# A change to a kernel

A Trainium2 kernel in raw Bass. Each change is traced through the code before it is run; then its result is given, and at the end why.

## The inputs

From the reference program:

~~~python
D_MODEL = 1024
BATCH = 1
SEQ = 512
DEPTH = 1
HEAD_DIM = 64
SB_WIDTH = D_MODEL // 2
N_HEADS_SB = SB_WIDTH // HEAD_DIM
DSA_WIDTH = D_MODEL // 2
N_HEADS_DSA = DSA_WIDTH // HEAD_DIM
KV_DIM = HEAD_DIM
IDX_HEADS = 8
IDX_DIM = 64
INDEX_TOPK_MAX = 256
BLOCK_Q = 128
REL_BUCKETS = 32
REL_MAX_DIST = 128
N_EXPERTS = 16
N_GROUPS = 4
EXPERTS_PER_GROUP = N_EXPERTS // N_GROUPS
TOP_K = 2
D_EXPERT = D_MODEL // 2
N_MOD = 6
EPS = 1e-6
IN_SIZES = [SB_WIDTH, SB_WIDTH, SB_WIDTH,
            DSA_WIDTH, KV_DIM, KV_DIM,
            IDX_HEADS * IDX_DIM, IDX_DIM, IDX_HEADS,
            D_MODEL, D_MODEL]
N_IN = int(sum(IN_SIZES))
IN_OFFSETS = [int(o) for o in np.cumsum(IN_SIZES)[:-1]]
kernel_name = "hybrid_stickbreak_dsa_grouped_moe_adaln"
_drawn_inputs = setup_inputs
def setup_inputs(seed: int = 0) -> dict:
    key = jax.random.key(seed)
    ks = jax.random.split(key, 20)
    f32 = jnp.float32
    nrm = lambda k, shape, s: jax.random.normal(k, shape, f32) * s
    return {
        "x": nrm(ks[0], (BATCH, SEQ, D_MODEL), 1.0),
        "c": nrm(ks[1], (BATCH, D_MODEL), 1.0),
        "w_ada": nrm(ks[2], (DEPTH, D_MODEL, N_MOD * D_MODEL), 0.5 * D_MODEL ** -0.5),
        "b_ada": nrm(ks[3], (DEPTH, N_MOD * D_MODEL), 0.02),
        "norm1_g": 1.0 + nrm(ks[4], (DEPTH, D_MODEL), 0.02),
        "w_in": nrm(ks[5], (DEPTH, D_MODEL, N_IN), D_MODEL ** -0.5),
        "q_norm_g": 1.0 + nrm(ks[6], (DEPTH, HEAD_DIM), 0.02),
        "k_norm_g": 1.0 + nrm(ks[7], (DEPTH, KV_DIM), 0.02),
        "rel_bias": nrm(ks[8], (REL_BUCKETS, N_HEADS_DSA), 0.5),
        "w_o_a": nrm(ks[9], (DEPTH, SB_WIDTH, D_MODEL), SB_WIDTH ** -0.5),
        "w_o_b": nrm(ks[10], (DEPTH, DSA_WIDTH, D_MODEL), DSA_WIDTH ** -0.5),
        "w_out": nrm(ks[11], (DEPTH, D_MODEL, D_MODEL), D_MODEL ** -0.5),
        "norm2_g": 1.0 + nrm(ks[12], (DEPTH, D_MODEL), 0.02),
        "router_w": nrm(ks[13], (D_MODEL, N_EXPERTS), D_MODEL ** -0.5),
        "router_b": nrm(ks[14], (N_EXPERTS,), 0.01),
        "w_gate": nrm(ks[15], (DEPTH, N_EXPERTS, D_MODEL, D_EXPERT), D_MODEL ** -0.5),
        "w_up": nrm(ks[16], (DEPTH, N_EXPERTS, D_MODEL, D_EXPERT), D_MODEL ** -0.5),
        "w_down": nrm(ks[17], (DEPTH, N_EXPERTS, D_EXPERT, D_MODEL), D_EXPERT ** -0.5),
    }
def setup_inputs(seed=0):
    import zlib
    import numpy as np
    out = dict(_drawn_inputs(seed))
    spreads = {}
    factors = {'norm1_g': 5.329,
     'q_norm_g': 8.0,
     'k_norm_g': 8.0,
     'rel_bias': 3.441,
     'norm2_g': 3.106,
     'router_b': 3.045}
    for name, (base, spread) in spreads.items():
        noise = np.random.default_rng([zlib.crc32(name.encode()), seed]).standard_normal(out[name].shape)
        drawn = base * np.exp(spread * noise) if base else spread * noise
        out[name] = __import__('jax').numpy.asarray(drawn.astype(out[name].dtype))
    for name, factor in factors.items():
        out[name] = (out[name] * factor).astype(out[name].dtype)
    return out
~~~

## The kernel

This version passes the check below. Parts that the changes do not touch are left out, as marked.

~~~python
from contextlib import ExitStack
import numpy as np
import concourse.bass as bass
from concourse import mybir
F32 = mybir.dt.float32
F32R = mybir.dt.float32r
BF16 = mybir.dt.bfloat16
I32 = mybir.dt.int32
ALU = mybir.AluOpType
ACT = mybir.ActivationFunctionType
AX = mybir.AxisListType
P = 128
D = 1024
S = 512
KD = D // P
NT = S // P
# ... lines 17 to 20 left out
N_EXP = 16
GROUPS = 4
EPG = N_EXP // GROUPS
# ... lines 24 to 32 left out
PASSES = S // P
# ... lines 34 to 39 left out
C_GB = C_GA + D
RAW = 4
# ... lines 42 to 48 stand in the diff
    exact = BUCKETS // 2
    f = np.maximum(dist, 1).astype(np.float32)
# ... lines 51 to 54 left out
def hybrid_layer(nc, x, c, w_ada, b_ada, norm1_g, w_in, q_norm_g, k_norm_g, rel_bias, w_o_a, w_o_b,
# ... lines 56 to 60 left out
    def at(name, shape, dt, kb):
        assert BASE + kb * 1024 + int(np.prod(shape[1:])) * (2 if dt == BF16 else 4) <= 229368
        return nc.alloc_sbuf_tensor_at(name, [P] + shape, dt, offset=BASE + int(kb * 1024))
    raw = [at(f"raw{i}", [CH], F32, 8 * i) for i in range(RAW)]
    w_hi = [at(f"w_hi{i}", [CH], F32R, 32 + 16 * i) for i in range(SPL)]
    w_lo = [at(f"w_lo{i}", [CH], F32R, 40 + 16 * i) for i in range(SPL)]
# ... lines 67 to 70 left out
    xres = at("xres", [NT, D], F32, 112)
# ... lines 72 to 113 left out
    g2row = at("g2row", [D], F32, 152)
    h2T = at("h2T", [KD, S], F32, 182)
    NG = NT * GROUPS
    r_gt = at("r_gt", [NG, EPG, EPG], F32, 132)
    r_ge = at("r_ge", [NG, EPG, EPG], F32, 133)
    r_top = at("r_top", [NG, EPG], F32, 134)
    r_pr = at("r_pr", [NG, EPG], F32, 134.5)
# ... lines 121 to 143 stand in the diff
        n = int(np.prod(shape)) * (2 if dt == BF16 else 4)
        small[0] = kb + (n + 31) // 32 * 32 / 1024
        return at(name, shape, dt, kb)
    ident = tiny("ident", [P])
    ones = tiny("ones", [P])
    negones = tiny("negones", [P])
    negtri = tiny("negtri", [P])
    before = tiny("before", [P])
# ... lines 152 to 154 left out
    iota = tiny("iota", [P])
# ... lines 156 to 158 left out
    rw = tiny("rw", [KD, N_EXP])
    rb = tiny("rb", [N_EXP])
    epsc = tiny("epsc", [1])
    wi = tiny("wi", [NT, HEADS])
    st = tiny("st", [NT, 10])
    m8 = [tiny(f"m8_{i}", [8]) for i in range(2)]
    nmax = tiny("nmax", [4])
# ... lines 166 to 171 stand in the diff
            return ctx.enter_context(nc.semaphore(name))
        wk = w_in[0].rearrange("(c k p) n -> c p k n", k=4, p=P)
        def cols(buf, n0, n1, nk=4):
            return buf[:, :].rearrange("p (k n) -> p k n", k=nk)[:, :, n0:n1]
        chunks = []
        def add_w(name, pieces, nk=4):
            chunks.append((name, nk, pieces))
# ... lines 179 to 211 left out
        N_RAW = len(chunks)
# ... lines 213 to 220 left out
        N_W = len(w_of)
        slot_count, fill = [0] * RAW, []
# ... lines 223 to 225 left out
        raw_in = [sem(f"raw_in{i}") for i in range(RAW)]
        chunk_split = sem("chunk_split")
        hi_ready = sem("hi_ready")
        w_used = sem("w_used")
        ld_x, ld_c, ld_rows, ld_small, ld_rel = (sem(n) for n in ("ld_x", "ld_c", "ld_rows", "ld_small", "ld_rel"))
        ld_toepA, ld_toepB, ld_x2, ld_g1, ld_r2, ld_g2 = (
# ... lines 232 to 234 left out
        st_bias, st_mod, st_out = sem("st_bias"), sem("st_mod"), sem("st_out")
        const_ready = sem("const_ready")
# ... lines 237 to 241 left out
        seg_ready = sem("seg_ready")
# ... lines 243 to 245 left out
        z_ps, z_soft, sp_ready, s_ps, a_ready = (
            sem(n) for n in ("z_ps", "z_soft", "sp_ready", "s_ps", "a_ready"))
        oa_ps, oa_hi, oa_sp = sem("oa_ps"), sem("oa_hi"), sem("oa_sp")
        side_ps, side_sb = sem("side_ps"), sem("side_sb")
        score_ok, score_cut = sem("score_ok"), sem("score_cut")
        mask_ready = sem("mask_ready")
        l_ps, l_sb, p_exp, p_norm, pT_ps, pT_sb = (
            sem(n) for n in ("l_ps", "l_sb", "p_exp", "p_norm", "pT_ps", "pT_sb"))
        ob_ps, ob_hi, ob_sp = sem("ob_ps"), sem("ob_hi"), sem("ob_sp")
        merged_ok, m_hi, m_sp = sem("merged_ok"), sem("m_hi"), sem("m_sp")
        x1_ready, h2_ss, h2_sd, h2_rows, h2_hiR, h2_sp = (
            sem(n) for n in ("x1_ready", "h2_ss", "h2_sd", "h2_rows", "h2_hi_ready", "h2_split"))
        h2T_ps, h2T_sb, r_ps, r_exp, r_sel, pos_ps, route_ok = (
            sem(n) for n in ("h2T_ps", "h2T_sb", "router_ps", "router_exp", "route_sel", "pos_ps", "route_ok"))
        r_lg = sem("router_logits")
# ... lines 261 to 271 stand in the diff
            SEGS += [(f"ga{half}", 0, True), (f"oa{half}", 1, True), (f"gb{half}", 0, True), (f"ob{half}", 1, True)]
        SEGS += [("wo0", 0, False), ("wo1", 1, False)]
        seg_at = {name: n for n, (name, _, _) in enumerate(SEGS)}
        def seg_done(name, m):
            return 4 * seg_at[name] + m + 1
# ... lines 277 to 281 left out
        used, n_used = [], 0
# ... lines 283 to 289 left out
        N_USED = n_used
        STEPS = [(h, i) for h in range(HEADS) for i in range(NT - 1, -1, -1)]
        OFF = [sum(S - P * j for j in range(i)) for i in range(NT)]
# ... lines 293 to 302 left out
        def _(sp):
            sp.dma_start(c_col[:, :], c[0].rearrange("(k p) -> p k", p=P),
                         allow_slow_non_contiguous=True).then_inc(ld_c, 16)
            def load(n):
                if n >= RAW:
                    sp.wait_ge(chunk_split, n - RAW + 1)
                name, nk, pieces = chunks[n]
                for a, b, src in pieces:
                    sp.dma_start(cols(raw[n % RAW], a, b, nk), src).then_inc(raw_in[n % RAW], 16)
            for n in range(3):
                load(n)
            sp.dma_start(xres[:, :, :], x[0].rearrange("(t p) d -> p t d", p=P)).then_inc(ld_x, 16)
# ... lines 315 to 347 stand in the diff
            def link(ins):
                n_chain[0] += 1
                ins.then_inc(pool_chain, 1)
                pool.wait_ge(pool_chain, n_chain[0])
            def tri(t, fill, op, base, cm, step):
                link(pool.affine_select(out=t[:, :], in_=t[:, :], compare_op=op, fill=fill, base=base,
                                        pattern=[[step, P]], channel_multiplier=cm))
            link(pool.memset(acc[:, :], 0.0))
            pool.dma_start(acc[0:1, :], b_ada[:, 0:2 * D]).then_inc(ld_bada, 16)
# ... lines 357 to 371 left out
            tri(neg_ge, 0.0, ALU.is_ge, 0, 1, -1)
            link(pool.memset(neg_gt[:, :], BIG_NEG))
# ... lines 374 to 379 stand in the diff
            pool.dma_start(rw[:, :, :], router_w.rearrange("(k p) e -> p k e", p=P)).then_inc(ld_small, 16)
# ... lines 381 to 384 left out
            pool.dma_start(toep_r[:, :, :], bass.AP(tensor=bias_d.tensor, offset=0,
# ... lines 386 to 388 left out
            for part in (1, 2):
                pool.wait_ge(seg_ready, seg_done(f"ada{part - 1}", 3))
                link(pool.memset(acc[:, :], 0.0))
                pool.dma_start(acc[0:1, :], b_ada[:, part * 2 * D:(part + 1) * 2 * D]).then_inc(ld_bada, 16)
# ... lines 393 to 397 left out
            for i in range(1, NT):
                pool.wait_ge(score_ok, HEADS * i)
                cut = score[(i - 1) % 2][:, P * i:P * i + P]
                pool.affine_select(out=cut, in_=cut, compare_op=ALU.is_ge, fill=FUTURE, base=0,
                                   pattern=[[-1, P]], channel_multiplier=1).then_inc(score_cut, 1)
# ... lines 403 to 410 left out
            pool.dma_start(xres[:, :, :], x[0].rearrange("(t p) d -> p t d", p=P)).then_inc(ld_x2, 16)
            pool.dma_start(gate1[:, :], mod_d[0][:, 0:D].partition_broadcast(P).rearrange("p a d -> p (a d)")).then_inc(ld_g1, 16)
# ... lines 413 to 420 stand in the diff
                pe.wait_ge(chunk_split, n + 1)
            def three(o, a, b, start, stop):
                pe.matmul(o, a[0], b[1], start=start, stop=False)
                pe.matmul(o, a[1], b[0], start=False, stop=False)
                return pe.matmul(o, a[0], b[0], start=False, stop=stop)
            def wpart(w, k, n0, n1):
                s_ = w % SPL
                return (w_hi[s_][:, 512 * k + n0:512 * k + n1], w_lo[s_][:, 512 * k + n0:512 * k + n1])
            def seg(name, X):
# ... lines 430 to 433 left out
                for ci, n in enumerate(raws):
                    split_ready(n)
                    for m in range(4):
                        for k in range(4):
                            kk = 4 * ci + k
# ... lines 439 to 577 left out
            def turn(u):
# ... lines 579 to 650 left out
            def gather(X, units):
                for u in units:
                    if u == 0:
                        pe.wait_ge(sel_ready, X + 2)
                    if not isinstance(X, int) or X > 0 or u >= 2:
                        pe.wait_ge(hg_sp, 2 * X + u - 1)
                    for kk in (2 * u, 2 * u + 1):
                        for tt in range(NT):
                            for n, part in enumerate((h2_hi, h2_lo)):
                                last = pe.matmul(ps[2 + u % 2][:, 2 * P * (kk % 2):2 * P * (kk % 2) + 2 * P],
# ... lines 661 to 766 stand in the diff
        def _(act):
            n_chain = [0]
            def link(ins):
                n_chain[0] += 1
                ins.then_inc(act_chain, 1)
                act.wait_ge(act_chain, n_chain[0])
            def high(n):
                w = w_of[n]
                act.wait_ge(raw_in[n % RAW], fill[n])
                if w >= SPL:
                    kind, value = used[w - SPL]
                    act.wait_ge(seg_ready if kind == "seg" else w_used, value)
                nk = 4
# ... lines 780 to 963 left out
            def rows_high(tt):
                act.wait_ge(h2_rows, tt + 1)
                if tt == 2:
                    act.wait_ge(seg_ready, seg_done("wo1", 3))
                act.activation(h2_hi[:, tt, :], h2f[tt][:, :], ACT.Copy).then_inc(h2_hiR, 1)
            def rows_turned(tt):
                for g in range(2):
                    n = 2 * tt + g
                    act.wait_ge(h2T_ps, n + 1)
                    act.activation(h2T[:, 4 * g:4 * g + 4, P * tt:P * tt + P],
                                   ps[n % 4][:, :].rearrange("p (k s) -> p k s", k=4), ACT.Copy).then_inc(h2T_sb, 1)
            mean_square(0)
            mean_square(1)
            for tt in range(NT):
                rows_high(tt)
                if tt + 2 < NT:
                    mean_square(tt + 2)
# ... lines 981 to 1076 stand in the diff
            with act.If(more > 0):
                with act.Fori(1, PASSES) as p:
                    expert_pass(p * N_EXP)
                act.nop()
        @block.vector
        def _(dve):
            n_chain = [0]
            def link(ins):
                n_chain[0] += 1
                ins.then_inc(dve_chain, 1)
                dve.wait_ge(dve_chain, n_chain[0])
# ... lines 1088 to 1162 left out
            def softplus(n):
                h, i = STEPS[n]
                w = S - P * i
                s_ = spb[h % 2][:, OFF[i]:OFF[i] + w]
# ... lines 1167 to 1314 left out
                norm2(tt)
            for tt in range(NT):
# ... lines 1317 to 1329 stand in the diff
                                   rb[:, :].unsqueeze(1).broadcast_to([P, NT, N_EXP]), ALU.add))
            dve.tensor_reduce(nmax[:, 0:NT], lg, AX.X, ALU.max, negate=True).then_inc(r_lg, 1)
            dve.wait_ge(r_exp, NT)
            link(dve.reciprocal(rsum[:, 0:NT], rsum[:, 0:NT]))
            link(dve.tensor_tensor(lg, lg, rsum[:, 0:NT].unsqueeze(2).broadcast_to([P, NT, N_EXP]), ALU.mult))
            pr = comb[:, :, :].rearrange("p t (g e) -> p (t g) e", g=GROUPS)
# ... lines 1336 to 1351 left out
            bestb = best.unsqueeze(2).broadcast_to([P, NG, EPG])
            dve.tensor_tensor(pr, r_top[:, :, :], bestb, ALU.mult).then_inc(r_sel, 1)
            link(dve.tensor_tensor(r_pr[:, :, :], r_pr[:, :, :], bestb, ALU.mult))
# ... lines 1355 to 1468 stand in the diff
    import concourse.bacc as bacc
# ... lines 1470 to 1473 left out
    args = [nc.dram_tensor(n, a.shape, mybir.dt.from_np(a.dtype), kind="ExternalInput").ap() for n, a in arrays.items()]
# ... lines 1475 to 1478 left out
~~~

## The check

Each version is built for the chip and then run in the instruction-level simulator with its race detector on. The run must end, and the outputs must be finite and agree with the reference within bounds. A version can fail by a data race, a semaphore race, a deadlock, NaN or inf, wrong values, a read of memory that it has not written, or a refusal by the build. The simulator fills memory that was never written with NaN and refuses most reads of bytes that still belong to an earlier tile.

## Change 1, to the kernel above

~~~diff
--- before.py
+++ after.py
@@ -42,7 +42,7 @@
 SPL = 3
 CH = 2048
 EC = 6
-E_RAW = 3
+E_RAW = 6
 E_SPL = 4
 def bucket_onehot():
     dist = np.maximum(S - 1 - np.arange(BIAS_LEN), 0)
@@ -121,23 +121,21 @@
     r_gs = at("r_gs", [NT, GROUPS], F32, 135)
     r_best = at("r_best", [NT, GROUPS], F32, 135.25)
     r_tot = at("r_tot", [NT], F32, 135.5)
-    yacc = at("yacc", [NT, D], F32, 128)
     hgT_hi = at("hgT_hi", [2, KD, P], F32R, 144)
     hgT_lo = at("hgT_lo", [2, KD, P], F32R, 152)
-    ye_hi = [at("ye_hi0", [D], F32R, 160), at("ye_hi1", [D], F32R, 186)]
-    ye_lo = [at("ye_lo0", [D], F32R, 164), at("ye_lo1", [D], F32R, 190)]
+    ys = [at(f"ys{i}", [D], F32, 160 + 4 * i) for i in range(2)]
     sel = at("sel", [NT, 2, P], F32R, 168)
     silu = at("silu", [F_EXP], F32, 172)
-    selT = [at(f"selT{i}", [NT, P], F32R, 174 + 2 * i) for i in range(2)]
     hid = at("hid", [F_EXP], F32, 178)
     hidT_hi = at("hidT_hi", [4, P], F32R, 180)
     hidT_lo = at("hidT_lo", [4, P], F32R, 182)
-    gate2 = at("gate2", [D], F32, 186)
+    gate2 = at("gate2", [D], F32, 174)
     posm = at("posm", [NT, N_EXP], F32, 184)
     comb = at("comb", [NT, N_EXP], F32, 184.5)
-    slot_w = at("slot_w", [2], F32, 185)
-    e_hi = w_hi + [at("w_hi3", [CH], F32R, 24)]
-    e_lo = w_lo + [at("w_lo3", [CH], F32R, 194)]
+    slot_t = at("slot_t", [NT, N_EXP, 4], F32R, 185)
+    e_raw = raw + [at("raw4", [CH], F32, 136), at("raw5", [CH], F32, 186)]
+    e_hi = w_hi + [at("w_hi3", [CH], F32R, 112)]
+    e_lo = w_lo + [at("w_lo3", [CH], F32R, 120)]
     small = [202.0]
     def tiny(name, shape, dt=F32):
         kb = small[0]
@@ -166,6 +164,10 @@
     rsum = tiny("rsum", [4])
     over_f = tiny("over_f", [1])
     over = tiny("over", [1], I32)
+    tid = tiny("tid", [NT])
+    counts = tiny("counts", [N_EXP])
+    slot_w = tiny("slot_w", [2])
+    slot_tok = tiny("slot_tok", [2], I32)
     with ExitStack() as ctx:
         ps = [ctx.enter_context(nc.psum_tensor(f"ps{i}", [P, 512], F32)) for i in range(8)]
         def sem(name):
@@ -261,11 +263,10 @@
         sel_ready, hg_ps, hg_hi, hg_sp, g_ps, u_ps, silu_ok, hid_ok, hidT_ps, hidT_h, hidT_sp = (
             sem(n) for n in ("sel_ready", "hg_ps", "hg_hi", "hg_split", "gate_ps", "up_ps", "silu_ok", "hid_ok",
                              "hidT_ps", "hidT_hi", "hidT_split"))
-        y_ps, y_hi, y_sp, selT_ps, selT_sb, sc_ps, yadd = (
-            sem(n) for n in ("y_ps", "y_hi", "y_split", "selT_ps", "selT_sb", "scatter_ps", "yadd"))
-        posm_ok = sem("posm_ok")
-        ws_ps, ws_sb, moe_over = sem("slot_weight_ps"), sem("slot_weight_sb"), sem("moe_over")
-        out_sb = sem("out_sb")
+        st_x1, idx_ok, y_sb, scat = sem("st_x1"), sem("slot_index"), sem("y_scaled"), sem("scattered")
+        tab_ok, ws_ps, posm_ok = sem("slot_table"), sem("slot_ps"), sem("posm_ok")
+        e_in = [sem(f"expert_in{i}") for i in range(E_RAW)]
+        e_top, e_split, e_used = sem("expert_hi"), sem("expert_split"), sem("expert_used")
         SEGS = [("ada0", 0, None), ("qa", 0, True), ("ka", 1, True), ("va", 0, False), ("qi", 1, True),
                 ("ada1", 0, None), ("misc", 1, None), ("qb", 0, False), ("ada2", 1, None)]
         for half in range(2):
@@ -315,33 +316,46 @@
             sp.dma_start(g1row[:, :], norm1_g.partition_broadcast(P).rearrange("p a d -> p (a d)")).then_inc(ld_rows, 16)
             for n in range(3, N_RAW):
                 load(n)
-            def expert_loads(q6, e, b):
-                gv = w_gate[0].rearrange("e (c k p) f -> e c p k f", k=4, p=P)
-                uv = w_up[0].rearrange("e (c k p) f -> e c p k f", k=4, p=P)
-                dv = w_down[0].rearrange("e (c k p) d -> e c p k d", k=2, p=P)
-                for cc in range(EC):
-                    r = (EC * b + cc) % E_RAW
-                    sp.wait_ge(chunk_split, q6 + (EC * b + cc) - E_RAW + 1 + N_RAW)
-                    src, nk = ((gv, 4), (uv, 4), (dv, 2))[cc // 2]
-                    sp.dma_start(raw[r][:, :].rearrange("p (k n) -> p k n", k=nk),
-                                 src[bass.ds(e, 1), cc % 2].rearrange("a p k n -> (a p) k n")
-                                 ).then_inc(raw_in[r], 16)
-            with sp.Fori(0, N_EXP // 2) as q:
-                for b in range(2):
-                    expert_loads(q * (2 * EC), q * 2 + b, b)
+            gv = w_gate[0].rearrange("e (c k p) f -> e c p k f", k=4, p=P)
+            uv = w_up[0].rearrange("e (c k p) f -> e c p k f", k=4, p=P)
+            dv = w_down[0].rearrange("e (c k p) d -> e c p k d", k=2, p=P)
+            def load_e(z, r, src, nk, e, h):
+                sp.dma_start(e_raw[r][:, :].rearrange("p (k n) -> p k n", k=nk),
+                             src[bass.ds(e, 1), h].rearrange("a p k n -> (a p) k n")).then_inc(e_in[r], 16)
+            def stage_loads(X, e, z0, first_):
+                for cc in range(4 if first_ else 6):
+                    r = (z0 + cc) % E_RAW
+                    z = EC * X + cc - (0 if first_ else 2)
+                    if not first_ or not isinstance(X, int):
+                        sp.wait_ge(e_split, z - E_RAW + 1) if not isinstance(z, int) or z >= E_RAW else None
+                    if isinstance(z, int) and z < E_RAW:
+                        if z < RAW:
+                            sp.wait_ge(chunk_split, N_RAW - RAW + 1 + z)
+                        elif z == RAW:
+                            sp.wait_ge(seg_ready, seg_done("oa1", 3))
+                        else:
+                            sp.wait_ge(r_ps, NT)
+                    if cc < 4:
+                        load_e(z, r, (gv, uv)[cc // 2], 4, e, cc % 2)
+                    else:
+                        load_e(z, r, dv, 2, e - 1, cc % 2)
+            def pass_loads(X0):
+                stage_loads(X0, 0, 0, True)
+                stage_loads(X0 + 1, 1, 4, False)
+                with sp.Fori(1, N_EXP // 2) as q:
+                    stage_loads(X0 + q * 2, q * 2, 4, False)
+                    stage_loads(X0 + q * 2 + 1, q * 2 + 1, 4, False)
+                for h in range(2):
+                    z = EC * (X0 + N_EXP) - 2 + h
+                    sp.wait_ge(e_split, z - E_RAW + 1)
+                    load_e(z, (4 + h) % E_RAW, dv, 2, N_EXP - 1, h)
+            pass_loads(0)
             sp.wait_ge(route_ok, 1)
             more = sp.value_load(over[0:1, 0:1], min_val=0, max_val=1)
             with sp.If(more > 0):
                 with sp.Fori(1, PASSES) as p:
-                    with sp.Fori(0, N_EXP // 2) as q:
-                        for b in range(2):
-                            expert_loads(p * (N_EXP * EC) + q * (2 * EC), q * 2 + b, b)
+                    pass_loads(p * N_EXP)
                 sp.nop()
-            ov = out[0].rearrange("(t p) d -> p t d", p=P)
-            for tt in range(NT):
-                sp.wait_ge(out_sb, tt + 1)
-                sp.dma_start(ov[:, tt], xres[:, tt]).then_inc(st_out, 16)
-            sp.wait_ge(st_out, 16 * NT)
         @block.gpsimd
         def _(pool):
             n_chain = [0]
@@ -374,6 +388,8 @@
             tri(neg_gt, 0.0, ALU.is_gt, 0, -1, 1)
             link(pool.memset(epsc[:, :], EPS))
             pool.iota(iota[:, :], pattern=[[1, P]], base=0, channel_multiplier=0,
+                      allow_small_or_imprecise_dtypes=True).then_inc(const_ready, 1)
+            pool.iota(tid[:, :], pattern=[[P, NT]], base=0, channel_multiplier=1,
                       allow_small_or_imprecise_dtypes=True).then_inc(const_ready, 1)
             pool.dma_start(qkg[:, 0:DH], q_norm_g.partition_broadcast(P).rearrange("p a d -> p (a d)")).then_inc(ld_small, 16)
             pool.dma_start(qkg[:, DH:2 * DH], k_norm_g.partition_broadcast(P).rearrange("p a d -> p (a d)")).then_inc(ld_small, 16)
@@ -413,8 +429,29 @@
             pool.wait_ge(seg_ready, seg_done("ob1", 3))
             for dst, src in ((shift2, mod_d[0][:, D:2 * D]), (amp2, mod_d[1][:, 0:D]), (g2row, norm2_g)):
                 pool.dma_start(dst[:, :], src.partition_broadcast(P).rearrange("p a d -> p (a d)")).then_inc(ld_r2, 16)
-            pool.wait_ge(moe_over, 1)
+            ov = out[0].rearrange("(t p) d -> p t d", p=P)
+            for tt in range(NT):
+                pool.wait_ge(x1_ready, NT + tt + 1)
+                pool.dma_start(ov[:, tt], xres[:, tt]).then_inc(st_x1, 16)
+            pool.wait_ge(h2_sp, NT)
+            pool.wait_ge(h2T_ps, 2 * NT)
             pool.dma_start(gate2[:, :], mod_d[1][:, D:2 * D].partition_broadcast(P).rearrange("p a d -> p (a d)")).then_inc(ld_g2, 16)
+            pool.wait_ge(st_x1, 16 * NT)
+            def scatter(X):
+                pool.wait_ge(y_sb, 2 * X + 2)
+                if X:
+                    pool.wait_ge(scat, 16 * X)
+                pool.indirect_dma_start(out[0], bass.IndirectOffsetOnAxis(slot_tok[:, X % 2:X % 2 + 1], 0),
+                                        ys[X % 2][:, :], None, compute_op=ALU.add).then_inc(scat, 16)
+            for X in range(N_EXP):
+                scatter(X)
+            pool.wait_ge(route_ok, 1)
+            more = pool.value_load(over[0:1, 0:1], min_val=0, max_val=1)
+            with pool.If(more > 0):
+                for X in range(N_EXP, PASSES * N_EXP):
+                    scatter(X)
+                pool.wait_ge(scat, 16 * PASSES * N_EXP)
+            pool.wait_ge(scat, 16 * N_EXP)
         @block.tensor
         def _(pe):
             def split_ready(n):
@@ -661,106 +698,82 @@
                                                  part[:, tt, P * kk:P * kk + P], sel[:, tt, :, :],
                                                  start=(tt == 0 and n == 0), stop=(tt == NT - 1 and n == 1))
                     last.then_inc(hg_ps, 1)
-            def turn_sel(X, b):
-                if b == 0:
-                    pe.wait_ge(ws_sb, X + 2)
+            def slot_table(X, e):
+                if not isinstance(X, int) or X > 0:
+                    pe.wait_ge(idx_ok, X)
                 else:
-                    pe.wait_ge(selT_sb, X)
-                for tt in range(NT):
-                    last = pe.transpose(ps[7][:, P * tt:P * tt + P], sel[:, tt, b, :].bitcast(F32), ident[:, :])
-                last.then_inc(selT_ps, 1)
-            def slot_weights(X, e):
-                if not isinstance(X, int) or X >= 2:
-                    pe.wait_ge(selT_sb, X)
+                    pe.wait_ge(tab_ok, 1)
                 for b in range(2):
                     for tt in range(NT):
-                        last = pe.matmul(ps[7][:, b:b + 1], sel[:, tt, b, :].bitcast(F32),
-                                         comb[:, tt, bass.ds(e + b, 1)], start=(tt == 0), stop=(tt == NT - 1))
+                        last = pe.matmul(ps[7][:, 4 * b:4 * b + 4], sel[:, tt, b, :],
+                                         slot_t[:, tt, bass.ds(e + b, 1), :].rearrange("p a n -> p (a n)"),
+                                         start=(tt == 0), stop=(tt == NT - 1))
                 last.then_inc(ws_ps, 2)
-            def scatter(X, ks):
-                for k in ks:
-                    tt, n = k // 2, k % 2
-                    if k == 0:
-                        pe.wait_ge(selT_sb, X + 2)
-                        pe.wait_ge(y_sp, 2 * X + 4)
-                    if k >= 2:
-                        pe.wait_ge(yadd, 4 * X + k - 1)
-                    o = ps[5 + k % 2][:, :]
-                    for b in range(2):
-                        pe.matmul(o, selT[b][:, tt, :], ye_lo[b][:, 512 * n:512 * n + 512], start=(b == 0), stop=False)
-                        last = pe.matmul(o, selT[b][:, tt, :], ye_hi[b][:, 512 * n:512 * n + 512], start=False,
-                                         stop=(b == 1))
-                    last.then_inc(sc_ps, 1)
-            def expert(X, e, b, first_, last_):
-                fresh = isinstance(X, int) and X == 0
-                for cc in range(4):
-                    pe.wait_ge(chunk_split, EC * X + cc + 1 + N_RAW)
-                    s_ = (EC * b + cc) % E_SPL
-                    if cc == 0:
-                        pe.wait_ge(hg_sp, 2 * (X - b) + 4)
-                        if not fresh:
-                            pe.wait_ge(silu_ok, X)
-                    if cc == 2 and not fresh:
-                        pe.wait_ge(hid_ok, X)
-                    for k in range(4):
-                        kk = 4 * (cc % 2) + k
-                        m = three(ps[cc // 2][:, :], (hgT_hi[:, b, kk, :], hgT_lo[:, b, kk, :]),
-                                  (e_hi[s_][:, 512 * k:512 * k + 512], e_lo[s_][:, 512 * k:512 * k + 512]),
-                                  kk == 0, kk == KD - 1)
-                    m.then_inc((w_used, g_ps, w_used, u_ps)[cc], 1)
-                    if not first_ and b == 0 and cc > 0:
-                        scatter(X - 2, (2 * cc - 2, 2 * cc - 1))
-                if b == 0:
-                    if not first_:
-                        scatter(X - 2, (6, 7))
-                elif not last_:
-                    gather(X + 1, (0, 1))
+            def up_chunk(X, cc, b, z0, z):
+                pe.wait_ge(e_split, z + 1)
+                s_ = (z0 + cc) % E_SPL
+                for k in range(4):
+                    kk = 4 * (cc % 2) + k
+                    m = three(ps[cc // 2][:, :], (hgT_hi[:, b, kk, :], hgT_lo[:, b, kk, :]),
+                              (e_hi[s_][:, 512 * k:512 * k + 512], e_lo[s_][:, 512 * k:512 * k + 512]),
+                              kk == 0, kk == KD - 1)
+                m.then_inc(e_used, 1)
+            def down(X, z0, z):
+                pe.wait_ge(hidT_sp, X + 1)
+                if not isinstance(X, int) or X > 0:
+                    pe.wait_ge(y_sb, 2 * X)
+                for h in range(2):
+                    pe.wait_ge(e_split, z + h + 1)
+                    s_ = (z0 + h) % E_SPL
+                    for n in range(2):
+                        for k in range(2):
+                            f = 2 * h + k
+                            a = D * k + 512 * n
+                            m = three(ps[5 + n][:, :], (hidT_hi[:, f, :], hidT_lo[:, f, :]),
+                                      (e_hi[s_][:, a:a + 512], e_lo[s_][:, a:a + 512]), f == 0, f == 3)
+                    m.then_inc(e_used, 1)
+            def turn_hid(X):
                 pe.wait_ge(hid_ok, X + 1)
-                if not fresh:
-                    pe.wait_ge(hidT_sp, X)
                 for f in range(4):
                     t = pe.transpose(ps[4][:, P * f:P * f + P], hid[:, P * f:P * f + P], ident[:, :])
                 t.then_inc(hidT_ps, 1)
+            def stage(X, e, b, first_, last_):
+                z0 = 0 if first_ else 4
+                z = EC * X - (0 if first_ else 2)
+                fresh = isinstance(X, int) and X == 0
                 if b == 0:
-                    turn_sel(X, 0)
-                    turn_sel(X + 1, 1)
-                elif not last_:
-                    slot_weights(X + 1, e + 1)
-                    gather(X + 1, (2, 3))
-                pe.wait_ge(hidT_sp, X + 1)
-                if b == 1:
-                    pe.wait_ge(y_sp, 2 * X)
-                elif not fresh:
-                    pe.wait_ge(yadd, 4 * X)
-                for cc in range(4, 6):
-                    pe.wait_ge(chunk_split, EC * X + cc + 1 + N_RAW)
-                    s_ = (EC * b + cc) % E_SPL
-                    for n in range(2):
-                        for k in range(2):
-                            f = 2 * (cc - 4) + k
-                            a = D * k + 512 * n
-                            m = three(ps[5 + n][:, :], (hidT_hi[:, f, :], hidT_lo[:, f, :]),
-                                      (e_hi[s_][:, a:a + 512], e_lo[s_][:, a:a + 512]), f == 0, f == 3)
-                    m.then_inc((w_used, y_ps)[cc - 4], 1)
+                    pe.wait_ge(hg_sp, 2 * X + 4)
+                if not fresh:
+                    pe.wait_ge(silu_ok, X)
+                up_chunk(X, 0, b, z0, z)
+                up_chunk(X, 1, b, z0, z + 1)
+                if not fresh:
+                    pe.wait_ge(hid_ok, X)
+                up_chunk(X, 2, b, z0, z + 2)
+                up_chunk(X, 3, b, z0, z + 3)
+                if b == 1 and not last_:
+                    gather(X + 1, range(4))
+                if not first_:
+                    down(X - 1, z0 + 4, z + 4)
+                turn_hid(X)
+                if b == 0:
+                    slot_table(X, e)
             def expert_pass(X0):
-                gather(X0, (0, 1))
-                slot_weights(X0, 0)
-                gather(X0, (2, 3))
-                expert(X0, 0, 0, True, False)
-                expert(X0 + 1, 1, 1, False, False)
+                gather(X0, range(4))
+                stage(X0, 0, 0, True, False)
+                stage(X0 + 1, 1, 1, False, False)
                 with pe.Fori(1, N_EXP // 2 - 1) as q:
-                    expert(X0 + q * 2, q * 2, 0, False, False)
-                    expert(X0 + q * 2 + 1, q * 2 + 1, 1, False, False)
-                expert(X0 + N_EXP - 2, N_EXP - 2, 0, False, False)
-                expert(X0 + N_EXP - 1, N_EXP - 1, 1, False, True)
-                scatter(X0 + N_EXP - 2, range(8))
+                    stage(X0 + q * 2, q * 2, 0, False, False)
+                    stage(X0 + q * 2 + 1, q * 2 + 1, 1, False, False)
+                stage(X0 + N_EXP - 2, N_EXP - 2, 0, False, False)
+                stage(X0 + N_EXP - 1, N_EXP - 1, 1, False, True)
+                down(X0 + N_EXP - 1, 4, EC * (X0 + N_EXP) - 2)
             pe.wait_ge(h2_sp, NT)
             expert_pass(0)
             pe.wait_ge(route_ok, 1)
             more = pe.value_load(over[0:1, 0:1], min_val=0, max_val=1)
             with pe.If(more > 0):
                 with pe.Fori(1, PASSES) as p:
-                    pe.wait_ge(yadd, p * (4 * N_EXP))
                     expert_pass(p * N_EXP)
                 pe.nop()
         @block.scalar
@@ -981,96 +994,64 @@
                 if tt:
                     rows_turned(tt - 1)
             rows_turned(NT - 1)
-            def high_e(X, cc, b):
-                z_ = EC * b + cc
-                s_ = z_ % E_SPL
-                act.wait_ge(raw_in[z_ % E_RAW], slot_count[z_ % E_RAW] + 32 * (X - b) + 16 * (z_ // E_RAW + 1))
-                if cc >= 4:
-                    act.wait_ge(*((w_used, N_USED + 3 * X + 1), (g_ps, X + 1))[cc - 4])
-                elif not isinstance(X, int) or X >= 1:
-                    act.wait_ge(*((w_used, N_USED + 3 * X - 1), (u_ps, X), (w_used, N_USED + 3 * X), (y_ps, X))[cc])
-                elif cc < SPL:
-                    kind, value = used[max(w for w in range(N_W) if w % SPL == cc)]
+            def high_e(z, zi, turn):
+                r, s_ = zi % E_RAW, zi % E_SPL
+                act.wait_ge(e_in[r], 16 * turn + 16 * (zi // E_RAW))
+                if not isinstance(z, int) or z >= E_SPL:
+                    act.wait_ge(e_used, z - E_SPL + 1)
+                elif z < SPL:
+                    kind, value = used[max(w for w in range(N_W) if w % SPL == z)]
                     act.wait_ge(seg_ready if kind == "seg" else w_used, value)
                 else:
-                    act.wait_ge(chunk_split, N_RAW)
-                act.activation(e_hi[s_][:, :], raw[z_ % E_RAW][:, :], ACT.Copy).then_inc(hi_ready, 1)
+                    act.wait_ge(h2_rows, NT)
+                    act.wait_ge(st_x1, 16 * NT)
+                act.activation(e_hi[s_][:, :], e_raw[r][:, :], ACT.Copy).then_inc(e_top, 1)
             for cc in range(3):
-                high_e(0, cc, 0)
+                high_e(cc, cc, 1)
             for tt in range(NT):
                 act.wait_ge(r_lg, 1)
                 act.activation(comb[:, tt, :], comb[:, tt, :], ACT.Exp, bias=nmax[:, tt:tt + 1],
                                accum_out=rsum[:, tt:tt + 1]).then_inc(r_exp, 1)
-            def y_high(X, b):
-                act.wait_ge(y_ps, X + 1)
-                if not isinstance(X, int) or X >= 2:
-                    act.wait_ge(sc_ps, 4 * (X - b))
-                for n in range(2):
-                    act.activation(ye_hi[b][:, 512 * n:512 * n + 512], ps[5 + n][:, :], ACT.Copy).then_inc(y_hi, 1)
             def hg_high(X, u):
                 act.wait_ge(hg_ps, 2 * X + u + 1)
                 act.activation(hgT_hi[:, :, 2 * u:2 * u + 2, :].rearrange("p b k s -> p k b s"),
                                ps[2 + u % 2][:, :].rearrange("p (k b s) -> p k b s", k=2, b=2), ACT.Copy).then_inc(hg_hi, 1)
-            def selT_copy(X, b):
-                act.wait_ge(selT_ps, X + 1)
-                if not isinstance(X, int) or X >= 2:
-                    act.wait_ge(sc_ps, 4 * (X - b))
-                act.activation(selT[b][:, :, :], ps[7][:, :].rearrange("p (t s) -> p t s", t=NT), ACT.Copy
-                               ).then_inc(selT_sb, 1)
-            def weight_copy(X):
-                act.wait_ge(ws_ps, X + 2)
-                if not isinstance(X, int) or X >= 2:
-                    act.wait_ge(hid_ok, X)
-                act.activation(slot_w[:, :], ps[7][:, 0:2], ACT.Copy).then_inc(ws_sb, 2)
-            def expert(X, b, first_, last_):
+            def stage(X, b, first_, last_):
+                z = EC * X - (0 if first_ else 2)
+                z0 = 0 if first_ else 4
+                nz, nz0 = EC * X + 4, 4
+                high_e(z + 3, z0 + 3, X + (1 if first_ else 0))
                 if not first_:
-                    y_high(X - 1, 1 - b)
-                high_e(X, 3, b)
-                high_e(X, 4, b)
-                act.wait_ge(g_ps, X + 1)
+                    high_e(z + 4, z0 + 4, X + (1 if first_ else 0))
+                act.wait_ge(e_used, z + 2)
                 if not isinstance(X, int) or X >= 1:
                     act.wait_ge(hid_ok, X)
                 act.activation(silu[:, :], ps[0][:, :], ACT.Silu).then_inc(silu_ok, 1)
-                high_e(X, 5, b)
-                if not last_:
-                    high_e(X + 1, 0, 1 - b)
+                if not first_:
+                    high_e(z + 5, z0 + 5, X + (1 if first_ else 0))
+                high_e(nz, nz0, X + 1)
                 if b == 1 and not last_:
-                    hg_high(X + 1, 0)
-                    hg_high(X + 1, 1)
+                    for u in range(4):
+                        hg_high(X + 1, u)
+                high_e(nz + 1, nz0 + 1, X + 1)
                 act.wait_ge(hidT_ps, X + 1)
-                if not isinstance(X, int) or X >= 1:
-                    act.wait_ge(y_ps, X)
                 act.activation(hidT_hi[:, :, :], ps[4][:, :].rearrange("p (k s) -> p k s", k=4), ACT.Copy
                                ).then_inc(hidT_h, 1)
-                if b == 0:
-                    selT_copy(X, 0)
-                    selT_copy(X + 1, 1)
-                elif not last_:
-                    weight_copy(X + 1)
-                    hg_high(X + 1, 2)
                 if not last_:
-                    high_e(X + 1, 1, 1 - b)
-                if b == 1 and not last_:
-                    hg_high(X + 1, 3)
-                if not last_:
-                    high_e(X + 1, 2, 1 - b)
+                    high_e(nz + 2, nz0 + 2, X + 1)
             def expert_pass(X0):
                 if not isinstance(X0, int):
                     for cc in range(3):
-                        high_e(X0, cc, 0)
-                hg_high(X0, 0)
-                hg_high(X0, 1)
-                weight_copy(X0)
-                hg_high(X0, 2)
-                hg_high(X0, 3)
-                expert(X0, 0, True, False)
-                expert(X0 + 1, 1, False, False)
+                        high_e(EC * X0 + cc, cc, X0 + 1)
+                for u in range(4):
+                    hg_high(X0, u)
+                stage(X0, 0, True, False)
+                stage(X0 + 1, 1, False, False)
                 with act.Fori(1, N_EXP // 2 - 1) as q:
-                    expert(X0 + q * 2, 0, False, False)
-                    expert(X0 + q * 2 + 1, 1, False, False)
-                expert(X0 + N_EXP - 2, 0, False, False)
-                expert(X0 + N_EXP - 1, 1, False, True)
-                y_high(X0 + N_EXP - 1, 1)
+                    stage(X0 + q * 2, 0, False, False)
+                    stage(X0 + q * 2 + 1, 1, False, False)
+                stage(X0 + N_EXP - 2, 0, False, False)
+                stage(X0 + N_EXP - 1, 1, False, True)
             expert_pass(0)
             act.wait_ge(route_ok, 1)
             more = act.value_load(over[0:1, 0:1], min_val=0, max_val=1)
@@ -1317,13 +1298,12 @@
                 dve.wait_ge(h2_hiR, tt + 1)
                 dve.tensor_tensor(h2_lo[:, tt, :], h2f[tt][:, :], h2_hi[:, tt, :].bitcast(F32), ALU.subtract
                                   ).then_inc(h2_sp, 1)
-            def low_e(X, cc, b):
-                z_ = EC * b + cc
-                s_ = z_ % E_SPL
-                dve.wait_ge(hi_ready, N_W + EC * X + cc + 1)
-                dve.tensor_tensor(e_lo[s_][:, :], raw[z_ % E_RAW][:, :], e_hi[s_][:, :].bitcast(F32), ALU.subtract
-                                  ).then_inc(chunk_split, 1)
-            low_e(0, 0, 0)
+            def low_e(z, zi):
+                r, s_ = zi % E_RAW, zi % E_SPL
+                dve.wait_ge(e_top, z + 1)
+                dve.tensor_tensor(e_lo[s_][:, :], e_raw[r][:, :], e_hi[s_][:, :].bitcast(F32), ALU.subtract
+                                  ).then_inc(e_split, 1)
+            low_e(0, 0)
             dve.wait_ge(r_ps, NT)
             lg = comb[:, :, :]
             link(dve.tensor_tensor(lg, ps[4][:, 0:NT * N_EXP].rearrange("p (t e) -> p t e", t=NT),
@@ -1355,114 +1335,115 @@
             link(dve.tensor_reduce(r_tot[:, :], r_pr[:, :, :].rearrange("p (t g) e -> p t (g e)", t=NT), AX.X, ALU.add))
             link(dve.reciprocal(r_tot[:, :], r_tot[:, :]))
             for cc in (1, 2):
-                low_e(0, cc, 0)
+                low_e(cc, cc)
             dve.wait_ge(pos_ps, 1)
-            link(dve.scalar_tensor_tensor(out=posm[:, :, :].rearrange("p t e -> p (t e)"), in0=ps[5][:, 0:NT * N_EXP],
-                                          scalar=1.0, in1=comb[:, :, :].rearrange("p t e -> p (t e)"),
-                                          op0=ALU.add, op1=ALU.mult))
-            link(dve.tensor_scalar(posm[:, :, :], posm[:, :, :], -1.0, None, ALU.add))
+            dve.tensor_copy(counts[:, :], ps[6][:, 0:N_EXP])
+            link(dve.tensor_tensor(posm[:, :, :], tid[:, :].unsqueeze(2).broadcast_to([P, NT, N_EXP]),
+                                   ps[5][:, 0:NT * N_EXP].rearrange("p (t e) -> p t e", t=NT), ALU.subtract))
+            dve.tensor_reduce(over_f[:, :], counts[:, :], AX.X, ALU.max)
+            link(dve.tensor_tensor(posm[:, :, :], posm[:, :, :], counts[:, :].unsqueeze(1).broadcast_to([P, NT, N_EXP]),
+                                   ALU.add))
+            rank = r_gt[:, :, :, :].rearrange("p a b c -> p (a b c)")[:, 0:NT * N_EXP].rearrange("p (t e) -> p t e", t=NT)
+            link(dve.tensor_tensor(rank, ps[5][:, 0:NT * N_EXP].rearrange("p (t e) -> p t e", t=NT), posm[:, :, :],
+                                   ALU.subtract))
+            link(dve.tensor_tensor(rank, rank, comb[:, :, :], ALU.mult))
+            link(dve.tensor_tensor(posm[:, :, :], posm[:, :, :], rank, ALU.add))
             link(dve.tensor_tensor(comb[:, :, :], r_pr[:, :, :].rearrange("p (t g) e -> p t (g e)", t=NT),
                                    r_tot[:, :].unsqueeze(2).broadcast_to([P, NT, N_EXP]), ALU.mult))
-            link(dve.tensor_reduce(over_f[:, :], ps[6][:, 0:N_EXP], AX.X, ALU.max))
             dve.tensor_scalar(over[:, :], over_f[:, :], P + 0.5, None, ALU.is_gt).then_inc(route_ok, 1)
+            def slot_rows():
+                dve.tensor_copy(slot_t[:, :, :, 0], tid[:, :].unsqueeze(2).broadcast_to([P, NT, N_EXP]))
+                link(dve.tensor_copy(slot_t[:, :, :, 1], comb[:, :, :]))
+                dve.tensor_tensor(slot_t[:, :, :, 2], comb[:, :, :], slot_t[:, :, :, 1].bitcast(F32), ALU.subtract
+                                  ).then_inc(tab_ok, 1)
             def pick(X, e):
                 if not isinstance(X, int) or X >= 2:
-                    dve.wait_ge(selT_ps, X)
+                    dve.wait_ge(hg_ps, 2 * X)
+                    dve.wait_ge(ws_ps, X)
                 for b in range(2):
                     dve.tensor_tensor(sel[:, :, b, :], iota[:, :].unsqueeze(1).broadcast_to([P, NT, P]),
                                       posm[:, :, bass.ds(e + b, 1)].broadcast_to([P, NT, P]), ALU.is_equal
                                       ).then_inc(sel_ready, 1)
-            def y_low(X, b):
+            def slot_index(X, b):
+                dve.wait_ge(ws_ps, X - b + 2)
+                if not isinstance(X, int) or X >= 2:
+                    dve.wait_ge(scat, 16 * (X - 1))
+                dve.tensor_copy(slot_tok[:, b:b + 1], ps[7][:, 4 * b:4 * b + 1])
+                dve.tensor_reduce(slot_w[:, b:b + 1], ps[7][:, 4 * b + 1:4 * b + 3], AX.X, ALU.add).then_inc(idx_ok, 1)
+            def scaled(X, b):
+                dve.wait_ge(e_used, EC * X + 10)
+                if not isinstance(X, int) or X >= 2:
+                    dve.wait_ge(scat, 16 * (X - 1))
+                dve.wait_ge(idx_ok, X + 1)
                 for n in range(2):
-                    dve.wait_ge(y_hi, 2 * X + n + 1)
-                    dve.tensor_tensor(ye_lo[b][:, 512 * n:512 * n + 512], ps[5 + n][:, :],
-                                      ye_hi[b][:, 512 * n:512 * n + 512].bitcast(F32), ALU.subtract).then_inc(y_sp, 1)
+                    dve.scalar_tensor_tensor(out=ys[b][:, 512 * n:512 * n + 512], in0=ps[5 + n][:, :],
+                                             scalar=slot_w[:, b:b + 1], in1=gate2[:, 512 * n:512 * n + 512],
+                                             op0=ALU.mult, op1=ALU.mult).then_inc(y_sb, 1)
             def hg_low(X, u):
                 dve.wait_ge(hg_hi, 2 * X + u + 1)
                 part = lambda t: t[:, :, 2 * u:2 * u + 2, :].rearrange("p b k s -> p k b s")
                 dve.tensor_tensor(part(hgT_lo), ps[2 + u % 2][:, :].rearrange("p (k b s) -> p k b s", k=2, b=2),
                                   part(hgT_hi).bitcast(F32), ALU.subtract).then_inc(hg_sp, 1)
-            def adds(X, ks):
-                for k in ks:
-                    tt, n = k // 2, k % 2
-                    dve.wait_ge(sc_ps, 4 * X + k + 1)
-                    ya = yacc[:, tt, 512 * n:512 * n + 512]
-                    dve.tensor_tensor(ya, ps[5 + k % 2][:, :], ya, ALU.add).then_inc(yadd, 1)
-            def expert(X, e, b, first_, last_):
-                if not first_:
-                    y_low(X - 1, 1 - b)
+            def stage(X, e, b, first_, second_, last_):
+                z = EC * X - (0 if first_ else 2)
+                z0 = 0 if first_ else 4
+                nz, nz0 = EC * X + 4, 4
+                if not first_ and not second_:
+                    scaled(X - 2, b)
+                low_e(z + 3, z0 + 3)
                 if b == 1 and not last_:
                     pick(X + 1, e + 1)
-                spread = not first_ and b == 0
-                low_e(X, 3, b)
-                if spread:
-                    adds(X - 2, (0, 1))
-                low_e(X, 4, b)
-                if spread:
-                    adds(X - 2, (2, 3))
-                low_e(X, 5, b)
-                if spread:
-                    adds(X - 2, (4, 5))
+                if not first_:
+                    low_e(z + 4, z0 + 4)
+                    low_e(z + 5, z0 + 5)
+                low_e(nz, nz0)
                 dve.wait_ge(silu_ok, X + 1)
-                dve.wait_ge(u_ps, X + 1)
-                dve.wait_ge(ws_sb, X - b + 2)
+                dve.wait_ge(e_used, z + 4)
                 if not isinstance(X, int) or X >= 1:
                     dve.wait_ge(hidT_ps, X)
-                dve.scalar_tensor_tensor(out=hid[:, :], in0=silu[:, :], scalar=slot_w[:, b:b + 1], in1=ps[1][:, :],
-                                         op0=ALU.mult, op1=ALU.mult).then_inc(hid_ok, 1)
-                if spread:
-                    adds(X - 2, (6, 7))
+                dve.tensor_tensor(hid[:, :], ps[1][:, :], silu[:, :], ALU.mult).then_inc(hid_ok, 1)
                 if b == 1 and not last_:
-                    hg_low(X + 1, 0)
-                    hg_low(X + 1, 1)
+                    for u in range(4):
+                        hg_low(X + 1, u)
+                low_e(nz + 1, nz0 + 1)
                 dve.wait_ge(hidT_h, X + 1)
                 dve.tensor_tensor(hidT_lo[:, :, :], ps[4][:, :].rearrange("p (k s) -> p k s", k=4),
                                   hidT_hi[:, :, :].bitcast(F32), ALU.subtract).then_inc(hidT_sp, 1)
                 if not last_:
-                    low_e(X + 1, 0, 1 - b)
-                if b == 1 and not last_:
-                    hg_low(X + 1, 2)
-                if not last_:
-                    low_e(X + 1, 1, 1 - b)
-                if b == 1 and not last_:
-                    hg_low(X + 1, 3)
-                if not last_:
-                    low_e(X + 1, 2, 1 - b)
+                    low_e(nz + 2, nz0 + 2)
+                slot_index(X, b)
             def expert_pass(X0):
                 pick(X0, 0)
                 if not isinstance(X0, int):
                     for cc in range(3):
-                        low_e(X0, cc, 0)
+                        low_e(EC * X0 + cc, cc)
                 for u in range(4):
                     hg_low(X0, u)
                 if isinstance(X0, int):
-                    link(dve.memset(yacc[:, :, :], 0.0))
-                expert(X0, 0, 0, True, False)
-                expert(X0 + 1, 1, 1, False, False)
-                with dve.Fori(1, N_EXP // 2 - 1) as q:
-                    expert(X0 + q * 2, q * 2, 0, False, False)
-                    expert(X0 + q * 2 + 1, q * 2 + 1, 1, False, False)
-                expert(X0 + N_EXP - 2, N_EXP - 2, 0, False, False)
-                expert(X0 + N_EXP - 1, N_EXP - 1, 1, False, True)
-                y_low(X0 + N_EXP - 1, 1)
-                adds(X0 + N_EXP - 2, range(8))
+                    slot_rows()
+                    dve.wait_ge(ld_g2, 16)
+                stage(X0, 0, 0, True, False, False)
+                stage(X0 + 1, 1, 1, False, True, False)
+                stage(X0 + 2, 2, 0, False, False, False)
+                stage(X0 + 3, 3, 1, False, False, False)
+                with dve.Fori(2, N_EXP // 2 - 1) as q:
+                    stage(X0 + q * 2, q * 2, 0, False, False, False)
+                    stage(X0 + q * 2 + 1, q * 2 + 1, 1, False, False, False)
+                stage(X0 + N_EXP - 2, N_EXP - 2, 0, False, False, False)
+                stage(X0 + N_EXP - 1, N_EXP - 1, 1, False, False, True)
+                scaled(X0 + N_EXP - 2, 0)
+                scaled(X0 + N_EXP - 1, 1)
+            dve.memset(slot_t[:, :, :, :].bitcast(F32), 0.0)
             expert_pass(0)
-            dve.wait_ge(yadd, 4 * N_EXP)
             more = dve.value_load(over[0:1, 0:1], min_val=0, max_val=1)
             with dve.If(more > 0):
                 with dve.Fori(1, PASSES) as p:
-                    dve.wait_ge(selT_ps, p * N_EXP)
+                    dve.wait_ge(hg_ps, p * (2 * N_EXP))
+                    dve.wait_ge(ws_ps, p * N_EXP)
                     dve.tensor_scalar(posm[:, :, :], posm[:, :, :], float(-P), None, ALU.add).then_inc(posm_ok, 1)
                     dve.wait_ge(posm_ok, p)
                     expert_pass(p * N_EXP)
-                    dve.wait_ge(yadd, (p + 1) * (4 * N_EXP))
                 dve.nop()
-            link(dve.memset(over_f[:, :], 0.0))
-            dve.memset(over_f[:, :], 0.0).then_inc(moe_over, 1)
-            dve.wait_ge(ld_g2, 16)
-            for tt in range(NT):
-                link(dve.tensor_tensor(yacc[:, tt, :], yacc[:, tt, :], gate2[:, :], ALU.mult))
-                dve.tensor_tensor(xres[:, tt, :], xres[:, tt, :], yacc[:, tt, :], ALU.add).then_inc(out_sb, 1)
 _INS = ["x", "c", "w_ada", "b_ada", "norm1_g", "w_in", "q_norm_g", "k_norm_g", "rel_bias", "w_o_a", "w_o_b", "w_out",
         "norm2_g", "router_w", "router_b", "w_gate", "w_up", "w_down"]
 def kernel(**inputs):
~~~

### Trace

1. Hunks in order.
 - Constants: `E_RAW` 3 to 6; `E_SPL` stays 4 and `EC` stays 6.
 - Layout: `yacc`, `ye_*`, `selT` go. `ys` is at 160/164, `gate2` at 174, `slot_t` at 185, `raw4` at 136, `raw5` at 186, `w_hi3` at 112, `w_lo3` at 120. New tinies are `tid`, `counts`, `slot_w`, `slot_tok`.
 - Semaphores: scatter/yadd family removed; `e_in[6]`, `e_top`, `e_split`, `e_used`, `idx_ok`, `y_sb`, `scat`, `st_x1`, `tab_ok` added.
 - SP: `stage_loads` and `pass_loads`; final output store gone.
 - Pool: `tid` iota, x1 store, `gate2` load, accumulate scatters.
 - PE: `slot_table`, `up_chunk`, `down`, `turn_hid`, `stage`.
 - ACT: new `high_e`, `stage`.
 - DVE: new `low_e`, rank arithmetic, `slot_rows`, `slot_index`, `scaled`, `stage`.

2. Layout. `slot_t` is 4*16*4*4 = 1024 bytes, 185 to 186, ending where `raw5` starts. `h2T` is 16 KiB from 182 to 198. `raw5` (z=5) waits `r_ps` NT, after the router matmuls that read h2T. `w_hi3`/`w_lo3` cover `xres` at 112 to 128; `high_e(3)` waits `h2_rows` NT and `st_x1` 16*NT, so the stored rows have been read. What else sat at 136 to 144 is in lines left out, so the `oa1` guard of `raw4` cannot be judged. `gate2` at 174 waits `h2_sp` and `h2T_ps`.

3. Rank arithmetic. With pos in `ps[5]` and comb as 0/1, posm = tid - pos + count; rank = (pos - posm)*comb; posm + rank gives pos for a chosen token and count + tid - pos otherwise. The 512 tokens get 512 distinct slots, the unchosen with weight 0. Does a scatter then repeat a row within one DMA, which the Trainium skill's DMA page says loses additions? Each slot holds one distinct token, so no. Consecutive scatters wait `scat` at 16*X.

4. Load numbering. Stage 0 loads z=0..3 into r=0..3. Stage 1 has z = 6+cc-2 = 4..9, r = 4,5,0,1,2,3. Stage 2 has z=10..15, r = 4,5,0,1,2,3 again; 10%6 = 4, consistent. Each load from z=6 waits `e_split` at z-5, so the chunk six back is split. `e_in[4]` for z=10: ACT calls `high_e(nz, nz0, X + 1)` with X=1, value 16*2+0 = 32, and raw4 has received z=4 and z=10. For z=7: zi=7, r=1, turn=1, value 32, matching z=1 and z=7. The raw ring closes, since six chunks per stage divide by six slots.

5. Does the same local numbering suit the split ring of 4? `r, s_ = zi % E_RAW, zi % E_SPL`, with zi from a z0 of 4 in every later stage. Stage 0: z=0..3 in s=0,1,2,3. Stage 1: z=4..9 with zi=4..9 in s=0,1,2,3,0,1. Stage 2: z=10 with zi=4 in s=0, z=11 in s=1, z=12 in s=2, z=13 in s=3, z=14 in s=0, z=15 in s=1. The global number would give 10%4 = 2. So z=8 and z=10 share slot 0, two chunks apart, and z=9 and z=11 share slot 1.
 PE agrees on slots: `down(X - 1, z0 + 4, z + 4)` at X=1 reads (8+h)%4, slots 0 and 1, for z=8,9. `up_chunk` at X=2 reads slot 0 for z=10.

6. What guards the write for z=10? `act.wait_ge(e_used, z - E_SPL + 1)` = `e_used >= 7`, meaning chunks 0..6 used. Slot 0's occupant is chunk 8, whose last reader raises `e_used` to 9. The guard names a chunk in slot 2, so it does not cover slot 0.

7. Do other waits close it? ACT stage 1 in order: high_e(7), high_e(8) (waits 5), wait `e_used` 6, silu, high_e(9) (waits 6), then high_e(10) (waits `e_in[4]` 32 and `e_used` 7). None concerns `down(0)`. The load for z=10 waits `e_split` at 5, also too early. PE stage 1 in order: chunks 4,5,6,7, then `gather(X + 1, range(4))` for X+1=2, then `down(0)`. Gather unit 2 waits `hg_sp` at 2*2+2-1 = 5, which needs `hg_high(2, 0)`, and ACT issues that after high_e(10). Thus the overwrite of `e_hi[0]` is issued before `down(0)` can begin: chunk 8's gate is the very order that guarantees the collision.

8. DVE side. `low_e(8)` reads `e_hi[0]` and writes `e_lo[0]` after `e_top >= 9`. ACT's high_e(10) waits for no `e_split` of 9, so it can overwrite `e_hi[0]` while `low_e(8)` reads it. `low_e(10)` waits only `e_top` 11 and overwrites `e_lo[0]` before the gather is released, since `hg_low` follows it. `down(0)` waits `e_split` at 9, which is satisfied, and reads slot 0 holding chunk 10. The ACT write and DVE read are unordered, and the values read by PE would be wrong besides.

9. Does the run get there? PE chunk 4 waits `silu_ok` 1, chunk 6 waits `hid_ok` 1; ACT and DVE stage 0 raise both after chunks 1 and 3. `turn_hid(0)` needs `hid_ok` 1, `slot_table(0)` needs `tab_ok`, raised by `slot_rows` before stage 0. No cycle appears before z=10.

10. Middle and last trips. At X=6, z=34..39; nz=40 in slot 0 waits `e_used` 37, while the slot's occupant 38 needs 39. At X=7, nz=46 waits 43, occupant 44 needs 45. At X=15, nz=94 and 95 are the final down chunks in slots 0,1, over 92 and 93 of `down(14)`, again short by two. The fault repeats at every stage from 1.

11. Remaining places. `slot_tok` rewrite for X waits `scat` 16*(X-1), the earlier user of that column. `scaled(X)` waits `e_used` 6X+10, exactly both down chunks of X. The `tid` iota adds a `const_ready` increment; its waiters are in lines left out. `slot_w` and `ps[7]` wait `ws_ps` and `idx_ok`.

12. Weighing: the split ring's two-apart reuse with a four-apart wait is met in the first pass, on every schedule. Wrong values would follow, but the race detector should meet the unordered accesses to `e_hi[0]`/`e_lo[0]` first. The forecast is a data race.

Verdict before the run: it fails with a data race (chance of passing: 4 in 100).

### Result

The version failed with a data race.

~~~text
RaceCondition: Single-core race (core 0)
WRITE(w_hi0_53) without proper synchronization with prior op READ(w_hi0_53) which is DVE instruction #548, but this WRITE is only synchronized with DVE instructions through #542.
Prior Instruction I-7828 : DVE TensorTensor wait:S[expert_hi]>=9 out=[dt.float32r@w_lo0_56_set:[[2048, 128], [1, 2048]]] in=[dt.float32@raw2_51_set:[[2048, 128], [1, 2048]], dt.float32@w_hi0_53_set:[[2048, 128], [1, 2048]]] op=AluOpType.subtract  update:S[expert_split]++1
Current Instruction I-6090 : ACT Activation wait:S[expert_used]>=7 out=[dt.float32r@w_hi0_53_set:[[2048, 128], [1, 2048]]] in=[dt.float32@raw4_143_set:[[2048, 128], [1, 2048]], 0, 1, 0] func=ActivationFunctionType.Copy  update:S[expert_hi]++1
~~~

## Trying a fix

Steps 5 to 8 found this. The message's wait `expert_used` 7 is `high_e(10)`; the read of `w_hi0` after `expert_hi` 9 is `low_e(8)`. Slot numbers must follow the global chunk number, which a stage start of 10 for `b == 0` restores on all three engines.

~~~diff
--- before.py
+++ after.py
@@ -739,5 +739,5 @@
                 t.then_inc(hidT_ps, 1)
             def stage(X, e, b, first_, last_):
-                z0 = 0 if first_ else 4
+                z0 = 0 if first_ else 10 - 6 * b
                 z = EC * X - (0 if first_ else 2)
                 fresh = isinstance(X, int) and X == 0
@@ -768,5 +768,5 @@
                 stage(X0 + N_EXP - 2, N_EXP - 2, 0, False, False)
                 stage(X0 + N_EXP - 1, N_EXP - 1, 1, False, True)
-                down(X0 + N_EXP - 1, 4, EC * (X0 + N_EXP) - 2)
+                down(X0 + N_EXP - 1, 10, EC * (X0 + N_EXP) - 2)
             pe.wait_ge(h2_sp, NT)
             expert_pass(0)
@@ -1019,9 +1019,11 @@
             def stage(X, b, first_, last_):
                 z = EC * X - (0 if first_ else 2)
-                z0 = 0 if first_ else 4
-                nz, nz0 = EC * X + 4, 4
-                high_e(z + 3, z0 + 3, X + (1 if first_ else 0))
+                z0 = 0 if first_ else 10 - 6 * b
+                turn = X + 1 if first_ else X - 1 + b
+                nz, nz0 = EC * X + 4, 4 + 6 * b
+                nturn = X + 1 - b
+                high_e(z + 3, z0 + 3, turn)
                 if not first_:
-                    high_e(z + 4, z0 + 4, X + (1 if first_ else 0))
+                    high_e(z + 4, z0 + 4, turn)
                 act.wait_ge(e_used, z + 2)
                 if not isinstance(X, int) or X >= 1:
@@ -1029,15 +1031,15 @@
                 act.activation(silu[:, :], ps[0][:, :], ACT.Silu).then_inc(silu_ok, 1)
                 if not first_:
-                    high_e(z + 5, z0 + 5, X + (1 if first_ else 0))
-                high_e(nz, nz0, X + 1)
+                    high_e(z + 5, z0 + 5, turn)
+                high_e(nz, nz0, nturn)
                 if b == 1 and not last_:
                     for u in range(4):
                         hg_high(X + 1, u)
-                high_e(nz + 1, nz0 + 1, X + 1)
+                high_e(nz + 1, nz0 + 1, nturn)
                 act.wait_ge(hidT_ps, X + 1)
                 act.activation(hidT_hi[:, :, :], ps[4][:, :].rearrange("p (k s) -> p k s", k=4), ACT.Copy
                                ).then_inc(hidT_h, 1)
                 if not last_:
-                    high_e(nz + 2, nz0 + 2, X + 1)
+                    high_e(nz + 2, nz0 + 2, nturn)
             def expert_pass(X0):
                 if not isinstance(X0, int):
@@ -1387,6 +1389,6 @@
             def stage(X, e, b, first_, second_, last_):
                 z = EC * X - (0 if first_ else 2)
-                z0 = 0 if first_ else 4
-                nz, nz0 = EC * X + 4, 4
+                z0 = 0 if first_ else 10 - 6 * b
+                nz, nz0 = EC * X + 4, 4 + 6 * b
                 if not first_ and not second_:
                     scaled(X - 2, b)
~~~

Two stages hold 12 chunks, so starts 4 and 10 agree with the global number modulo both 4 and 6. Chunk 10 now takes slot 2, whose occupant 6 is covered by `e_used` 7. The lowered turns keep every `e_in` count: chunk 10 still waits for 32. The stage order shows no cycle under the now correct waits. Hidden faults in scatter, `slot_t` or `raw4`'s left-out neighbours remain the main risk. Chance of passing: 76 in 100.

The patched version deadlocked.

~~~text
DeadlockException: Deadlock detected!
simulate(): machine quiescent with 5 timeline(s) still parked — deadlock:
  The program has branches, so an instruction said to be still to come may never run.
  Core 0: DVE is stuck at I-8124 (EventSemaphore, just before kernel.py:1381): expert_used (Sem210) is 96 and must be >= 100. PE I-4276 (Matmult, kernel.py:462) would have added 1, but PE has gone past it and it hasn't run.
  Core 0: SP is stuck at I-8690 (EventSemaphore): barrier_Pool_Activation_PE_DVE_SP_release (Sem97) is 0 and must be >= 1. PL I-8693 (EventSemaphore) would add 4, but comes 155 instructions after I-754, where PL is stuck.
[cut]
~~~

### A second try, on top of the first

The run got past chunk 10, so the first fault is gone; another it hid now shows. DVE waits for `expert_used` 100 where it is 96. In `scaled(X, b)` the wait is `EC * X + 10`: 6 of its counts are X's own stage, 4 the next stage's up chunks, since `down(X)` follows those. For expert 15 that is 100. After the last stage no up chunks follow: `down(X0 + N_EXP - 1, ...)` uses chunks 94 and 95 directly and ends at 96, which is `EC * X + 6`. `scaled(14)` needs 94 and is right. PE's later increments stand in the branch. The message puts Pool at I-754, likely `scatter(15)` waiting for `y_sb`; the rest is cut. Only the last call in each pass needs the lower count.

~~~diff
--- before.py
+++ after.py
@@ -1373,6 +1373,6 @@
                 dve.tensor_copy(slot_tok[:, b:b + 1], ps[7][:, 4 * b:4 * b + 1])
                 dve.tensor_reduce(slot_w[:, b:b + 1], ps[7][:, 4 * b + 1:4 * b + 3], AX.X, ALU.add).then_inc(idx_ok, 1)
-            def scaled(X, b):
-                dve.wait_ge(e_used, EC * X + 10)
+            def scaled(X, b, end=False):
+                dve.wait_ge(e_used, EC * X + (6 if end else 10))
                 if not isinstance(X, int) or X >= 2:
                     dve.wait_ge(scat, 16 * (X - 1))
@@ -1435,5 +1435,5 @@
                 stage(X0 + N_EXP - 1, N_EXP - 1, 1, False, False, True)
                 scaled(X0 + N_EXP - 2, 0)
-                scaled(X0 + N_EXP - 1, 1)
+                scaled(X0 + N_EXP - 1, 1, True)
             dve.memset(slot_t[:, :, :, :].bitcast(F32), 0.0)
             expert_pass(0)
~~~

The final wait becomes 96, exactly the count after chunk 95 in the first pass and `EC * (X0 + N_EXP)` in later ones, so both down chunks are done when `ps[5]` and `ps[6]` are read. `y_sb` then reaches 32 and the last scatter can go. The other counts, recounted for stage 15 and the next pass, close. What remains is the scatter's index and sums, and end values not yet compared. Chance of passing: 83 in 100.

The patched version passed the check.

The passing run bears out both patches together, though it was not run on a chip. They cure both faults and give up nothing: `high_e` keeps its four-chunk distance. The first try's "no cycle under the now correct waits" was wrong: `scaled(15)` waited for a count that PE could not reach while DVE stood there. The second cause's "X's own stage" should be expert X's own six chunks, since stage X runs `down(X - 1)`. That Pool stood in `scatter(15)` stays a guess.

## Why change 1 failed

Slot and wait must count chunks alike. This comes from the code: before the change `(EC * b + cc) % E_SPL` ran over the 12 chunks of two experts, which 4 divides. The second rule is that a wait's target must be a count the producer reaches without work that itself needs the waiter to go on; the removed `y_ps` gave each expert its own count, whatever PE ran between.

A chip would be harmed (not run): `down(0)` follows a gather that needs `hg_high(2, 0)`, and ACT, a strict FIFO by the Trainium skill's PSUM page, issues that after `high_e(10)`. The down product would read gate weights.

The trace in hindsight. Steps 5 to 8 decided it, and the first message confirms the pair of step 8.

Step 11 is false: "`scaled(X)` waits `e_used` 6X+10, exactly both down chunks of X". That holds for X = 0 to 14 in the first pass, but not for X = 15. The race came first, so only the run after the first patch showed the hang.

Step 3 took the 0/1 content of `comb` from left-out lines. The `raw4` region and the `const_ready` waiters also rest on left-out lines; the patched version keeps both and passes, so as far as the check goes those doubts close.

To carry over. When one chunk stream feeds two rings of different sizes through a stage-local index, check that the index agrees with the global chunk number, up to one fixed shift, modulo both sizes. Also test each closed-form semaphore target on the peeled last stage.
